# A change to a kernel

A Trainium2 kernel in raw Bass for eight cores. Each change is traced through the code before it is run; then its result is given, and at the end why.

## The inputs

From the reference program:

~~~python
D_MODEL = 2048
BATCH = 2
SEQ = 4096
DEPTH = 1
HEAD_DIM = 128
N_HEADS_DIL = 8
D_DIL = N_HEADS_DIL * HEAD_DIM
DIL_PATTERNS = ((128, 1), (512, 4), (2048, 16))
BLOCK = 128
N_GROUPS_SG = 4
SG_CHUNK = 128
SG_GROUP_DIM = 128
D_SG = N_GROUPS_SG * SG_GROUP_DIM
N_HEADS_MEM = 4
D_MEM_ATTN = N_HEADS_MEM * HEAD_DIM
N_MEM = 256
D_MIX = D_DIL + D_SG + D_MEM_ATTN
D_IN_PROJ = 3 * D_DIL + 2 * D_SG + D_MEM_ATTN
N_BUCKETS = 32
MAX_DISTANCE = 2048
D_FF = -(-(8 * D_MODEL) // (3 * 256)) * 256
DEEPNORM_ALPHA = (2 * DEPTH) ** 0.25
DEEPNORM_BETA = (8 * DEPTH) ** -0.25
LN_EPS = 1e-5
kernel_name = "hybrid_dilated_sgmlp_memxattn_deepnorm_block"
def setup_inputs(seed: int = 0) -> dict:
    key = jax.random.key(seed)
    ks = jax.random.split(key, 20)
    n = jax.random.normal
    f32 = jnp.float32
    return {
        "x": n(ks[0], (BATCH, SEQ, D_MODEL), f32),
        "mem": n(ks[1], (BATCH, N_MEM, D_MODEL), f32),
        "w_in": n(ks[2], (DEPTH, D_MODEL, D_IN_PROJ), f32) * D_MODEL ** -0.5,
        "rel_bias": n(ks[3], (N_BUCKETS, N_HEADS_DIL), f32) * 0.5,
        "sg_ln_g": 1.0 + 0.02 * n(ks[4], (DEPTH, D_SG), f32),
        "sg_ln_b": 0.02 * n(ks[5], (DEPTH, D_SG), f32),
        "w_spatial": n(ks[6], (DEPTH, N_GROUPS_SG, SG_CHUNK, SG_CHUNK), f32) * SG_CHUNK ** -0.5,
        "b_spatial": 1.0 + 0.02 * n(ks[7], (DEPTH, N_GROUPS_SG, SG_CHUNK), f32),
        "w_mem_kv": n(ks[8], (DEPTH, D_MODEL, 2 * D_MEM_ATTN), f32) * D_MODEL ** -0.5,
        "w_out": n(ks[9], (DEPTH, D_MIX, D_MODEL), f32) * (D_MIX ** -0.5 * DEEPNORM_BETA),
        "ln1_g": 1.0 + 0.02 * n(ks[10], (DEPTH, D_MODEL), f32),
        "ln1_b": 0.02 * n(ks[11], (DEPTH, D_MODEL), f32),
        "w_gate": n(ks[12], (DEPTH, D_MODEL, D_FF), f32) * D_MODEL ** -0.5,
        "w_up": n(ks[13], (DEPTH, D_MODEL, D_FF), f32) * D_MODEL ** -0.5,
        "w_down": n(ks[14], (DEPTH, D_FF, D_MODEL), f32) * (D_FF ** -0.5 * DEEPNORM_BETA),
        "ln2_g": 1.0 + 0.02 * n(ks[15], (DEPTH, D_MODEL), f32),
        "ln2_b": 0.02 * n(ks[16], (DEPTH, D_MODEL), f32),
    }
~~~

## The kernel

This version passes the check below. Parts that the changes do not touch are left out, as marked.

~~~python
import contextlib
import math
import numpy as np
import concourse.bass as bass
import concourse.mybir as mybir
from concourse.bass_utils import run_bass_kernel_spmd
F32 = mybir.dt.float32
BF16 = mybir.dt.bfloat16
AF = mybir.ActivationFunctionType
ALU = mybir.AluOpType
K = 1024
NF = 44
ALPHA = float(2.0 ** 0.25)
SCALE = float(128.0 ** -0.5)
# ... lines 15 to 21 left out
KA = list(range(8, 16)) + list(range(7))
KB = KA + [7]
# ... lines 24 to 27 left out
OWN_T = list(range(16, 24))
HALO_T = list(range(15, -1, -1))
V_ORDER = [(p, t) for p in range(4) for t in OWN_T] + [(p, t) for p in range(4) for t in HALO_T]
V_SEQ = {pt: n for n, pt in enumerate(V_ORDER)}
def head_units(h):
    units = [("r1", i) for i in range(4)] + [("r4", i) for i in range(4)] + [("r16", i) for i in range(4)]
# ... lines 34 to 51 stand in the diff
    for h in range(8):
        for u in head_units(h):
            key = (h,) + u
            if u[0] != "mem":
                st_of[key] = st_n % 2
                st_prev[key] = st_last.get(st_n % 2)
                st_last[st_n % 2] = key
                st_n += 1
            slots = []
            for _ in range(2 if u[0] == "mem" else 1):
                slots.append(pt_n % 4)
                pt_n += 1
            pt_of[key] = slots
            pt_prev[key] = [pt_last.get(s) for s in slots]
            for s in slots:
                pt_last[s] = key
# ... lines 68 to 70 left out
def build_program():
    nc = bass.Bass("TRN2", target_bir_lowering=False)
    def din(name, shape):
        return nc.dram_tensor(name, shape, F32, kind="ExternalInput")
# ... lines 75 to 113 left out
    ocatT = A("ocatT", [128, 16, 1024], BF16, 96 * K)
    ring = [A(f"ring{i}", [128, 16, 256], BF16, (128 + 8 * i) * K) for i in range(4)]
    def headset(b, off):
        return dict(QT=A(f"QT{b}", [128, 1024], BF16, off), Q16=A(f"QS{b}", [128, 16, 64], BF16, off + 2 * K),
                    KN=A(f"KN{b}", [128, 1536], BF16, off + 4 * K), KH=A(f"KH{b}", [128, 16, 128], BF16, off + 7 * K),
                    KO=A(f"KO{b}", [128, 16, 64], BF16, off + 11 * K))
# ... lines 120 to 126 left out
    acc = A("acc", [128, 2, 1024], F32, 187 * K)
# ... lines 128 to 155 left out
    woc = [A(f"woc{c}", [128, 16, 512], BF16, 16 * c * K) for c in range(4)]
# ... lines 157 to 181 left out
    def Yc(c):
        return Y0[:, :, :] if c == 0 else Y1[:, c - 1, :, :] if c < 5 else Y5[:, :, :]
    def Yt(c, t):
        return Yc(c)[:, t, :] if c < 6 else Yr[t % 4][:, (c - 6) * 256:(c - 5) * 256]
    def xtile(k, t):
        if t < 16:
# ... lines 188 to 195 stand in the diff
        return halo + own if h == 7 else own + halo
    def by_dve(name):
        if name[0] == "v":
            return V_SEQ[name[1:]] % 2 == 0
        if name[0] == "km":
            return name[1] % 2 == 0
        if name[0] == "vm":
            return name[2] % 2 == 0
        return name[0] in ("ko", "kh") and name[2] in ((0,) if name[0] == "ko" else (3, 1))
    with contextlib.ExitStack() as st:
# ... lines 206 to 208 left out
        full = [sem(f"full{b}") for b in range(8)]
# ... lines 210 to 229 left out
        rdm_ready, rden, normed = sem("rdm_ready"), sem("rden"), sem("normed")
        ln1_var, ln1_std, x1_piece, xb_piece = sem("ln1_var"), sem("ln1_std"), sem("x1_piece"), sem("xb_piece")
        ln2_var, ln2_std, y_piece = sem("ln2_var"), sem("ln2_std"), sem("y_piece")
        dve_step, act_step = sem("dve_step"), sem("act_step")
        PS = {}
        def bank(name):
            return psf[PS[name][0]]
        def wait_full(e, name):
            e.wait_ge(full[PS[name][0]], PS[name][1])
        def wait_free(e, name):
            e.wait_ge(free[PS[name][0]], PS[name][1])
        p_nth, p_n = {}, [0] * 4
        for h in range(8):
            for u in head_units(h):
# ... lines 244 to 247 left out
        with nc.Block() as block:
            @block.tensor
            def _(e):
                def begin(name):
                    n = len(PS)
                    PS[name] = (n % 8, n // 8 + 1)
                    if n >= 8:
                        e.wait_ge(free[n % 8], n // 8)
                    return psf[n % 8]
                GT = [(g, tb) for g in range(4) for tb in range(2)]
                for g, tb in GT:
                    begin(("u", g, tb))
                for s in range(9):
                    e.wait_ge(p0_in[s], 32)
                    if s < 8:
                        for k in KS[s]:
                            for g, tb in GT:
                                e.matmul(bank(("u", g, tb))[:, :], lhsT=uw[:, k, g * 128:(g + 1) * 128],
                                         rhs=xTo[:, k, tb * 512:(tb + 1) * 512], start=(k == 0), stop=False)
                    else:
                        for g, tb in GT:
                            for k in KS[s]:
                                ins = e.matmul(bank(("u", g, tb))[:, :], lhsT=uw[:, k, g * 128:(g + 1) * 128],
                                               rhs=xTo[:, k, tb * 512:(tb + 1) * 512], start=False, stop=(k == 15))
                            ins.then_inc(full[PS["u", g, tb][0]], 1)
                def group(name, lhs, rhs, width=512, n=16):
                    ps = begin(name)
                    for k in range(n):
                        ins = e.matmul(ps[:, 0:width], lhsT=lhs(k), rhs=rhs(k), start=(k == 0), stop=(k == n - 1))
                    ins.then_inc(full[PS[name][0]], 1)
                for pi in range(2):
# ... lines 279 to 281 left out
                    if pi == 0:
                        e.wait_ge(consts, 3)
                        for r in range(3):
                            ps = begin(("rel", r))
                            e.matmul(ps[:, 0:384], lhsT=relrep[:, :, :].rearrange("p a h -> p (a h)"), rhs=ohs[:, r, :],
                                     start=True, stop=True).then_inc(full[PS["rel", r][0]], 1)
                def v_group(p, t):
                    group(("v", p, t), lambda k: xtile(k, t), lambda k: ring[p][:, k, :], 256)
                def mix_group(i):
                    g, half = i // 2, i % 2
                    pv = begin(("mix", i))[:, :].rearrange("p (c i) -> p c i", i=128)
                    e.wait_ge(vln_ready, 4 * half + 4)
                    for ch in range(4):
                        ins = e.matmul(pv[:, ch, :], lhsT=vln[:, 4 * half + ch, g * 128:(g + 1) * 128], rhs=wsTm[:, g, :],
                                       start=True, stop=True)
                    ins.then_inc(full[PS["mix", i][0]], 1)
                for p in range(4):
# ... lines 299 to 301 left out
                    for j, t in enumerate(OWN_T):
# ... lines 303 to 331 left out
                def qk_feed(h):
                    e.wait_ge(ring_in[h % 2], 16 * (h // 2 + (2 if h % 2 == 0 else 3)))
                    sl = ring[h % 2]
                    for name in qk_names(h):
                        c0 = 0 if name[0] == "q" else 128
                        ps = begin(name)
                        for k in range(16):
                            rhs = xTh[:, name[2], k, :] if name[0] == "kh" else xTo[:, k, name[2] * 512:(name[2] + 1) * 512]
                            ins = e.matmul(ps[:, :], lhsT=sl[:, k, c0:c0 + 128], rhs=rhs, start=(k == 0), stop=(k == 15))
                            if k == 15:
                                ins.then_inc(full[PS[name][0]], 1)
                            yield
                def wo0_feed():
# ... lines 345 to 360 stand in the diff
                    if kind == "mem":
                        hm, tb = i // 2, i % 2
                        wait_free(e, ("qm", hm, tb))
                        if i == 0:
                            wait_free(e, ("km", 3))
                            wait_free(e, ("km", 2))
                        for m in range(2):
                            e.matmul(begin(("ms", i, m))[:, :], lhsT=KmT[:, hm, m * 128:(m + 1) * 128],
                                     rhs=ocatT[:, 12 + hm, tb * 512:(tb + 1) * 512],
# ... lines 370 to 378 stand in the diff
                        for j in range(4):
                            c = 4 * i + j
                            e.matmul(sh[:, j, :], lhsT=KH[:, c, :], rhs=Q16[:, c, :], start=True, stop=True)
                        for a in range(2):
                            c = 4 * i + 2 * a
                            ins = e.matmul(so[:, a, :], lhsT=KO[:, c:c + 2, :].rearrange("p c i -> p (c i)"),
                                           rhs=Q16[:, c:c + 2, :].rearrange("p c i -> p (c i)"), start=True, stop=True)
                    else:
                        sv = ps[:, :].rearrange("p (b t q) -> p b t q", b=2, t=2, q=128)
                        for blk in range(2):
                            n = 2 * i + blk if kind == "r1" else blk
                            if kind == "r1":
                                kcur, kprev = KN[:, 512 + 128 * n:640 + 128 * n], KN[:, 384 + 128 * n:512 + 128 * n]
                                qs = QT[:, 128 * n:128 * n + 128]
                            else:
                                kcur, kprev = cols(KN, i + 512 * (n + 1), 4, 128), cols(KN, i + 512 * n, 4, 128)
                                qs = cols(QT, i + 512 * n, 4, 128)
                            e.matmul(sv[:, blk, 0, :], lhsT=kcur, rhs=qs, start=True, stop=True)
                            ins = e.matmul(sv[:, blk, 1, :], lhsT=kprev, rhs=qs, start=True, stop=True)
                    ins.then_inc(full[PS["S", h, kind, i][0]], 1)
                def weighted(h, kind, i):
                    if kind == "mem":
                        hm = i // 2
                        pa, pb = pt_of[h, "mem", i]
                        bd, bn = begin(("md", i)), begin(("mn", i))
# ... lines 404 to 409 left out
                        e.matmul(bd[:, :], lhsT=vones[:, VOWN, :], rhs=pTt[pb][:, :], start=False,
                                 stop=True).then_inc(full[PS["md", i][0]], 1)
                        e.matmul(bn[:, :], lhsT=Vm[:, 0, hm * 128:(hm + 1) * 128], rhs=pTt[pa][:, :], start=True, stop=False)
                        e.matmul(bn[:, :], lhsT=Vm[:, 1, hm * 128:(hm + 1) * 128], rhs=pTt[pb][:, :], start=False,
                                 stop=True).then_inc(full[PS["mn", i][0]], 1)
# ... lines 415 to 417 left out
                    ps = begin(("pv", h, kind, i))
                    ov = ps[:, :].rearrange("p (a q) -> p a q", a=2)
                    if i == 0:
                        if kind == "r1":
# ... lines 422 to 427 left out
                    if kind == "r16":
# ... lines 429 to 436 left out
                        ins = e.matmul(ov[:, 1, :], lhsT=vones[:, V16A, :], rhs=pt[:, 0:256], start=False, stop=True)
                    else:
                        for blk in range(2):
                            if kind == "r1":
# ... lines 441 to 446 left out
                            num, den = ov[:, 0, blk * 128:(blk + 1) * 128], ov[:, 1, blk * 128:(blk + 1) * 128]
                            e.matmul(num, lhsT=Vt[:, vcur, :], rhs=pc, start=True, stop=False)
                            e.matmul(num, lhsT=Vt[:, vprev, :], rhs=pp, start=False, stop=True)
                            e.matmul(den, lhsT=vones[:, VOWN, :], rhs=pc, start=True, stop=False)
                            ins = e.matmul(den, lhsT=vones[:, valid, :], rhs=pp, start=False, stop=True)
# ... lines 452 to 472 stand in the diff
                                   start=(j == 0), stop=(j == 15))
                    if j == 15:
                        ins.then_inc(full[PS["wo", t, c][0]], 1)
                def transposes(t):
                    e.wait_ge(xb_piece, 3 * t + 3)
                    for half in range(2):
                        pb = begin(("tr", t, half))[:, :].bitcast(BF16)
                        for kk in range(8):
                            k = half * 8 + kk
                            ins = e.transpose(out=pb[:, kk * 128:(kk + 1) * 128], in_=xb[t % 2][:, k * 128:(k + 1) * 128],
                                              identity=identb[:, :])
# ... lines 484 to 491 stand in the diff
                        for c in range(1, 4):
                            e.wait_ge(wo_in[c], 32)
                            held[c] = begin(("wo", 0, c))
                            for j in range(15):
                                wo_mm(c, 0, held[c], j)
                        e.wait_ge(normed, 8)
                        wo_c0(0)
                        wo_mm(1, 0, held[1], 15)
                    else:
                        wo_c0(t)
                        ps = begin(("wo", t, 1))
                        for j in range(16):
                            wo_mm(1, t, ps, j)
                    if t >= 2:
                        transposes(t - 2)
                    for c in (2, 3):
                        if t == 0:
                            wo_mm(c, 0, held[c], 15)
                        else:
                            ps = begin(("wo", t, c))
                            for j in range(16):
                                wo_mm(c, t, ps, j)
                transposes(6)
                for n, (f, tb) in enumerate(GU_ORDER):
# ... lines 516 to 532 left out
            def _(e):
                steps = 0
                for g in range(4):
                    for tb in range(2):
                        name = ("u", g, tb)
                        wait_full(e, name)
                        e.activation(out=uT[:, g, tb * 512:(tb + 1) * 512], in_=bank(name)[:, :],
                                     func=AF.Gelu_apprx_tanh).then_inc(free[PS[name][0]], 1)
                for pi in range(2):
                    for t in range(8):
                        name = ("vg", pi, t)
                        wait_full(e, name)
                        e.activation(out=vg[:, t, pi * 256:(pi + 1) * 256], in_=bank(name)[:, 0:256],
                                     func=AF.Gelu_apprx_tanh).then_inc(free[PS[name][0]], 1)
                def v_evac(p, t):
# ... lines 548 to 554 left out
                    e.copy(out=vst[n % NVST][:, :], in_=bank(name)[:, 0:256]).then_inc(free[PS[name][0]], 1)
                for p in range(4):
                    for j, t in enumerate(OWN_T):
# ... lines 558 to 571 left out
                for h in (1, 3):
                    name = ("km", h)
                    wait_full(e, name)
                    e.copy(out=KmT[:, h, :], in_=bank(name)[:, 0:256]).then_inc(free[PS[name][0]], 1)
# ... lines 576 to 580 left out
                for pi in range(2):
                    name = ("vm", pi, 1)
                    wait_full(e, name)
                    e.copy(out=Vm[:, 1, pi * 256:(pi + 1) * 256], in_=bank(name)[:, 0:256]).then_inc(free[PS[name][0]], 1)
# ... lines 585 to 590 left out
                def qk_evac(name):
                    kind, h, tb = name
                    if kind != "q" and by_dve(name):
                        return
                    H = hs[h % 2]
                    ps = bank(name)
                    wait_full(e, name)
                    by_16 = ps[:, :].rearrange("p (i c) -> p c i", c=16)
                    if kind == "q":
                        e.mul(out=H["QT"][:, tb * 512:(tb + 1) * 512], in_=ps[:, :], mul=SCALE)
                        ins = e.mul(out=H["Q16"][:, :, 32 * tb:32 * tb + 32], in_=by_16, mul=SCALE)
                    elif kind == "ko":
                        e.copy(out=H["KN"][:, 512 + tb * 512:1024 + tb * 512], in_=ps[:, :])
                        ins = e.copy(out=H["KO"][:, :, 32 * tb:32 * tb + 32], in_=by_16)
                    else:
                        ins = e.copy(out=H["KH"][:, :, 32 * tb:32 * tb + 32], in_=by_16)
                    ins.then_inc(free[PS[name][0]], 1)
                def free_probabilities(key):
                    for was in pt_prev[key]:
                        if was is not None:
                            wait_full(e, ("mn", was[2]) if was[1] == "mem" else ("pv",) + was)
                def exps(h, kind, i):
                    key = (h, kind, i)
                    free_probabilities(key)
                    if kind == "mem":
                        for m in range(2):
                            name = ("ms", i, m)
                            wait_full(e, name)
                            e.activation(out=pTt[pt_of[key][m]][:, :], in_=bank(name)[:, :],
                                         func=AF.Exp).then_inc(free[PS[name][0]], 1)
                        return
                    s = pt_of[key][0]
                    if key == (0, "r1", 0):
                        for b in range(NVST):
                            e.wait_ge(vst_out[b], 16 * 8)
                    wait_free(e, ("S",) + key)
                    e.activation(out=pTt[s][:, :], in_=stt[st_of[key]][:, :], func=AF.Exp).then_inc(p_ready[s], 1)
                def weighted_evac(h, kind, i):
                    if kind == "mem":
                        wait_full(e, ("md", i))
                        if i >= 1:
                            wait_free(e, ("mn", i - 1))
                        e.activation(out=rdm[:, :], in_=bank(("md", i))[:, :], func=AF.Ln).then_inc(free[PS["md", i][0]], 1)
                        wait_free(e, ("md", i))
                        e.activation(out=rdm[:, :], in_=rdm[:, :], func=AF.Exp, scale=-1.0).then_inc(rdm_ready, 1)
                    elif kind == "r1" and i % 2 == 1:
                        name = ("pv", h, kind, i)
                        wait_full(e, name)
                        if h >= 1:
# ... lines 640 to 665 stand in the diff
                    for i, (cs, src) in enumerate(((slice(0, 512), xc0[:, t, :]), (slice(512, 1280), xr[t % 3][:, 0:768]),
                                                   (slice(1280, 2048), xr[t % 3][:, 768:1536]))):
                        e.wait_ge(x1_piece, 3 * t + i + 1)
                        e.copy(out=xb[t % 2][:, cs], in_=src).then_inc(xb_piece, 1)
                def transposed(t):
                    for half in range(2):
                        name = ("tr", t, half)
                        wait_full(e, name)
                        e.copy(out=x1T[:, half * 8:half * 8 + 8, t * 128:(t + 1) * 128],
                               in_=bank(name)[:, :].bitcast(BF16).rearrange("p (k d) -> p k d", d=128)).then_inc(free[PS[name][0]], 1)
# ... lines 676 to 685 left out
                for n, (f, tb) in enumerate(GU_ORDER):
# ... lines 687 to 690 left out
                    e.activation(out=sgt[tb][:, :], in_=bank(name)[:, :], func=AF.Silu).then_inc(free[PS[name][0]], 1)
# ... lines 692 to 697 left out
            def _(e):
                steps = 0
                e.memset(relx[32:33, :], -30000.0).then_inc(dve_step, 1)
                steps += 1
# ... lines 702 to 704 left out
                e.wait_ge(dve_step, steps)
# ... lines 706 to 709 left out
                for r in range(3):
                    name = ("rel", r)
                    wait_full(e, name)
                    e.tensor_copy(out=gsb[:, r, :], in_=bank(name)[:, 0:384]).then_inc(free[PS[name][0]], 1)
                def v_evac(p, t):
# ... lines 715 to 721 left out
                    e.tensor_copy(out=vst[n % NVST][:, :], in_=bank(name)[:, 0:256]).then_inc(free[PS[name][0]], 1)
                for p in range(4):
                    for j, t in enumerate(OWN_T):
                        v_evac(p, t)
                        if p < 2 and j % 2 == 1:
# ... lines 727 to 731 left out
                            steps += 1
                            e.wait_ge(dve_step, steps)
                            e.bn_aggr(out=mv[:, 0:2], in_=stats_b[:, c, :]).then_inc(dve_step, 1)
                            steps += 1
                            e.wait_ge(dve_step, steps)
# ... lines 737 to 740 left out
                            e.wait_ge(dve_step, steps)
# ... lines 742 to 744 left out
                            e.wait_ge(dve_step, steps)
# ... lines 746 to 765 left out
                for h in (0, 2):
                    name = ("km", h)
                    wait_full(e, name)
                    e.tensor_copy(out=KmT[:, h, :], in_=bank(name)[:, 0:256]).then_inc(free[PS[name][0]], 1)
                for t in HALO_T:
                    v_evac(1, t)
                for pi in range(2):
                    name = ("vm", pi, 0)
                    wait_full(e, name)
                    e.tensor_copy(out=Vm[:, 0, pi * 256:(pi + 1) * 256], in_=bank(name)[:, 0:256]).then_inc(free[PS[name][0]], 1)
# ... lines 776 to 780 left out
                def qk_evac(name):
                    kind, h, tb = name
                    if kind == "q" or not by_dve(name):
                        return
                    H = hs[h % 2]
                    ps = bank(name)
                    wait_full(e, name)
                    by_16 = ps[:, :].rearrange("p (i c) -> p c i", c=16)
                    if kind == "ko":
                        e.tensor_copy(out=H["KN"][:, 512 + tb * 512:1024 + tb * 512], in_=ps[:, :])
                        ins = e.tensor_copy(out=H["KO"][:, :, 32 * tb:32 * tb + 32], in_=by_16)
                    else:
                        if tb == 3:
                            e.tensor_copy(out=H["KN"][:, 0:512], in_=ps[:, :])
                        ins = e.tensor_copy(out=H["KH"][:, :, 32 * tb:32 * tb + 32], in_=by_16)
                    ins.then_inc(free[PS[name][0]], 1)
                def add_bias(h, kind, i):
                    if kind == "mem":
                        return
                    key = (h, kind, i)
                    name = ("S",) + key
                    if i == 0:
                        if kind == "r1":
                            e.wait_ge(t1_in, 16 * (h + 1))
                        elif kind == "r4":
                            e.wait_ge(t4_in, 16 * (h + 1))
                        else:
                            e.wait_ge(t16_in, 48 * (h + 1))
                    if key == (0, "r1", 0):
                        for b in range(NVST):
                            e.wait_ge(vst_out[b], 16 * 8)
                    wait_full(e, name)
                    was = st_prev[key]
                    if was is not None:
                        e.wait_ge(p_ready[pt_of[was][0]], p_nth[was])
                    s, ps = stt[st_of[key]], bank(name)
                    if kind == "r16":
                        e.tensor_tensor(out=s[:, 0:256].rearrange("p (j i) -> p j i", i=64),
                                        in0=ps[:, 0:256].rearrange("p (j i) -> p j i", i=64),
                                        in1=T16h[:, :].unsqueeze(1).broadcast_to([128, 4, 64]), op=ALU.add)
                        ins = e.tensor_tensor(out=s[:, 256:512].rearrange("p (a q) -> p a q", q=128),
                                              in0=ps[:, 256:512].rearrange("p (a q) -> p a q", q=128),
                                              in1=T16o[:, :].unsqueeze(1).broadcast_to([128, 2, 128]), op=ALU.add)
                    else:
                        T = T1 if kind == "r1" else T4
                        ins = e.tensor_tensor(out=s[:, :].rearrange("p (b j) -> p b j", b=2),
                                              in0=ps[:, :].rearrange("p (b j) -> p b j", b=2),
                                              in1=T[:, :].unsqueeze(1).broadcast_to([128, 2, 256]), op=ALU.add)
                    ins.then_inc(free[PS[name][0]], 1)
                def weighted_evac(h, kind, i):
                    if kind == "mem":
                        name = ("mn", i)
                        hm, tb = i // 2, i % 2
                        wait_full(e, name)
                        e.wait_ge(rdm_ready, i + 1)
                        e.tensor_tensor(out=ocatT[:, 12 + hm, tb * 512:(tb + 1) * 512], in0=bank(name)[:, :], in1=rdm[:, :],
                                        op=ALU.mult).then_inc(free[PS[name][0]], 1)
                        return
                    name = ("pv", h, kind, i)
                    ps = bank(name)
                    if kind == "r1":
                        if i % 2 == 1:
                            return
                        wait_full(e, name)
                        if h >= 1:
                            e.wait_ge(normed, h)
                        ins = e.tensor_copy(out=acc[:, :, 256 * i:256 * i + 256], in_=ps[:, :].rearrange("p (a q) -> p a q", a=2))
                    elif kind == "r4":
                        wait_full(e, name)
                        if i == 0:
                            wait_free(e, ("pv", h, "r1", 2))
                            wait_free(e, ("pv", h, "r1", 3))
                            wait_free(e, ("pv", h, "r1", 1))
                        to = acc[:, :, i:i + 4 * 255 + 1:4]
                        ins = e.tensor_tensor(out=to, in0=ps[:, :].rearrange("p (a q) -> p a q", a=2), in1=to, op=ALU.add)
                    else:
                        wait_full(e, name)
                        if i == 0:
                            wait_free(e, ("pv", h, "r4", 3))
                        to = acc[:, :, :].rearrange("p a (i c) -> p a c i", c=16)[:, :, 4 * i:4 * i + 4, :]
                        ins = e.tensor_tensor(out=to, in0=ps[:, :].rearrange("p (a c i) -> p a c i", a=2, i=64), in1=to, op=ALU.add)
                    ins.then_inc(free[PS[name][0]], 1)
                def head_norm(h):
                    e.wait_ge(rden, h + 1)
                    e.tensor_tensor(out=ocatT[:, h, :], in0=acc[:, 0, :], in1=acc[:, 1, :], op=ALU.mult).then_inc(normed, 1)
                def wo0_evac(t):
                    name = ("wo0", t)
                    wait_full(e, name)
                    if t == 0:
                        e.wait_ge(xc0_in, 16)
                    e.scalar_tensor_tensor(out=xc0[:, t, :], in0=xc0[:, t, :], scalar=ALPHA, in1=bank(name)[:, :],
# ... lines 872 to 896 stand in the diff
                    wait_full(e, name)
                    wait_free(e, ("wo0", t))
                    e.tensor_tensor(out=xc0[:, t, :], in0=bank(name)[:, :], in1=xc0[:, t, :],
                                    op=ALU.add).then_inc(free[PS[name][0]], 1)
                    wait_free(e, name)
                    e.bn_stats(out=stats_c[:, t, 0, :], in_=xc0[:, t, :])
                def wo_evac(t, c):
# ... lines 904 to 908 left out
                    e.scalar_tensor_tensor(out=ap, in0=ap, scalar=ALPHA, in1=bank(name)[:, :], op0=ALU.mult,
# ... lines 910 to 912 left out
                def ln1_norm(t, steps):
# ... lines 914 to 916 left out
                    steps += 1
                    e.wait_ge(dve_step, steps)
# ... lines 919 to 921 left out
                    for ap, cs in ((xc0[:, t, :], slice(0, 512)), (xr[t % 3][:, 0:768], slice(512, 1280)),
# ... lines 923 to 925 left out
                        steps += 1
                        e.wait_ge(dve_step, steps)
                        e.scalar_tensor_tensor(out=ap, in0=ap, scalar=mv[:, 2:3], in1=ln1b[:, cs], op0=ALU.mult,
                                               op1=ALU.add).then_inc(x1_piece, 1)
                    return steps
                for t in range(8):
                    wo0b_evac(t)
                    wo_evac(t, 1)
                    if t >= 1:
                        steps = ln1_norm(t - 1, steps)
                    wo_evac(t, 2)
                    wo_evac(t, 3).then_inc(dve_step, 1)
                    steps += 1
                    e.wait_ge(dve_step, steps)
                    e.bn_aggr(out=mv_c[:, t, 0:2], in_=stats_c[:, t, :, :].rearrange("p c s -> p (c s)")).then_inc(dve_step, 1)
                    steps += 1
                    e.wait_ge(dve_step, steps)
                    e.tensor_scalar_add(out=mv_c[:, t, 2:3], in0=mv_c[:, t, 1:2], scalar1=LN_EPS).then_inc(ln1_var, 1)
                steps = ln1_norm(7, steps)
                for f, tb in GU_ORDER:
# ... lines 946 to 948 left out
                    e.tensor_tensor(out=hT_ap(f, slice(tb * 512, (tb + 1) * 512)), in0=bank(name)[:, :], in1=sgt[tb][:, :],
                                    op=ALU.mult).then_inc(free[PS[name][0]], 1)
                def ln2_norm(t, steps):
# ... lines 952 to 954 left out
                    steps += 1
                    e.wait_ge(dve_step, steps)
                    if t == 0:
                        e.wait_ge(ln2_in, 32)
                    for ap, lo, n in ((Y1[:, :, t, :], 256, 4), (Y5[:, t:t + 1, :], 1280, 1), (Y0[:, t:t + 1, :], 0, 1),
# ... lines 960 to 964 left out
                        steps += 1
                        e.wait_ge(dve_step, steps)
# ... lines 967 to 969 left out
                for c, t in DN_ORDER:
# ... lines 971 to 981 left out
                    ins = e.bn_stats(out=stats_d[:, t, c, :], in_=ap)
                    if c == 7:
                        ins.then_inc(dve_step, 1)
                        steps += 1
                        e.wait_ge(dve_step, steps)
                        e.bn_aggr(out=mv_d[:, t, 0:2], in_=stats_d[:, t, :, :].rearrange("p c s -> p (c s)")).then_inc(dve_step, 1)
                        steps += 1
                        e.wait_ge(dve_step, steps)
                        e.tensor_scalar_add(out=mv_d[:, t, 2:3], in0=mv_d[:, t, 1:2], scalar1=LN_EPS).then_inc(ln2_var, 1)
                        if t >= 1:
                            steps = ln2_norm(t - 1, steps)
                steps = ln2_norm(7, steps)
            @block.gpsimd
            def _(e):
# ... lines 996 to 1038 left out
                for h in range(6):
                    wait_full(e, qk_names(h)[-1])
                    cast(ring[h % 2][:, :, :], piece(d_winqk, h + 2)).then_inc(ring_in[h % 2], 16)
                def load_wo(c):
                    v = d_wout.ap()[c].rearrange("p (k c) -> p k c", c=512)
                    for i in range(2):
                        cast(woc[c][:, 8 * i:8 * i + 8, :], v[:, 8 * i:8 * i + 8, :]).then_inc(wo_in[c], 16)
                wait_full(e, ("kh", 7, 0))
# ... lines 1047 to 1053 left out
                e.wait_ge(normed, 8)
# ... lines 1055 to 1076 left out
            def _(e):
# ... lines 1078 to 1121 left out
                for h in range(7):
                    wait_full(e, ("pv", h, "r1", 3))
                    load_V1(h + 1)
                    wait_full(e, ("pv", h, "r4", 3))
                    load_V4(h + 1)
                    wait_full(e, ("pv", h, "r16", 3))
                    load_V16(h + 1)
                wait_full(e, qk_names(7)[-1])
# ... lines 1130 to 1132 left out
                wait_full(e, ("S", 6, "r16", 3))
                load_xr(0)
                load_xr(1)
                e.wait_ge(normed, 8)
# ... lines 1137 to 1255 left out
~~~

## The check

Each version is built for the chip and then run in the instruction-level simulator with its race detector on. The run must end, and the outputs must be finite and agree with the reference within bounds. A version can fail by a data race, a semaphore race, a deadlock, NaN or inf, wrong values, a read of memory that it has not written, or a refusal by the build. The simulator fills memory that was never written with NaN and refuses most reads of bytes that still belong to an earlier tile.

## Change 1, to the kernel above

~~~diff
--- before.py
+++ after.py
@@ -34,18 +34,16 @@
     for j, i in enumerate(MEM_OF[h]):
         units.insert(6 + 4 * j, ("mem", i))
     return units
-def feed_plan(sizes, n):
-    left, pos, plan = sum(sizes), 0, []
-    ends = [sum(sizes[:g + 1]) for g in range(len(sizes))]
-    for i in range(n):
-        q = -(-left // (2 * (n - i)))
-        slots = []
-        for _ in range(2):
-            m = min(q, left)
-            slots.append((m, [g for g, e in enumerate(ends) if pos < e <= pos + m]))
-            pos, left = pos + m, left - m
-        plan.append(slots)
-    return plan
+LAG = 2
+SEQ = [(h,) + u for h in range(8) for u in head_units(h)]
+def feed_plan(groups, n):
+    left, pos, plan = len(groups), 0, []
+    end = {g: i for i, g in enumerate(groups)}
+    for i in range(2 * n):
+        m = -(-left // max(2 * n - 1 - i, 1))
+        plan.append((m, sorted((g for g, e in end.items() if pos <= e < pos + m), key=end.get)))
+        pos, left = pos + m, left - m
+    return [plan[2 * i:2 * i + 2] for i in range(n)]
 def unit_buffers():
     st_n = pt_n = 0
     st_of, pt_of, st_prev, pt_prev, st_last, pt_last = {}, {}, {}, {}, {}, {}
@@ -188,8 +186,16 @@
             return xTh[:, t // 4, k, (t % 4) * 128:(t % 4 + 1) * 128]
         return xTo[:, k, (t - 16) * 128:(t - 15) * 128]
     st_of, pt_of, st_prev, pt_prev = unit_buffers()
-    qk_plan = {h: feed_plan([16] * 8, len(head_units(h))) for h in range(7)}
-    wo_plan = feed_plan([15] * 8, 12)
+    plans = {h: feed_plan([g for g in range(8) for _ in range(16)], len(head_units(h))) for h in range(7)}
+    WO0 = [(t, k) for t in range(8) for k in KA if t >= 2 or k != 6]
+    plans[7] = feed_plan([t for t, k in WO0], 12)
+    def slots_of(n):
+        h = SEQ[n][0]
+        return plans[h][n - sum(len(head_units(x)) for x in range(h))]
+    def unit_index(n):
+        return n - sum(len(head_units(x)) for x in range(SEQ[n][0]))
+    def head_ends(n):
+        return n + 1 == len(SEQ) or SEQ[n + 1][0] != SEQ[n][0]
     def qk_names(h):
         own = [("q", h, 0), ("q", h, 1), ("ko", h, 0), ("ko", h, 1)]
         halo = [("kh", h, 3), ("kh", h, 2), ("kh", h, 1), ("kh", h, 0)]
@@ -345,16 +351,16 @@
                     e.wait_ge(wo_in[0], 32)
                     e.wait_ge(mixed, 8)
                     wait_free(e, ("mn", 7))
-                    for t in range(8):
-                        ps = begin(("wo0", t))
-                        for j, k in enumerate(KA):
-                            if t == 0 and k == 6:
-                                e.wait_ge(normed, 7)
-                            ins = e.matmul(ps[:, :], lhsT=ocatT[:, k, t * 128:(t + 1) * 128], rhs=woc[0][:, k, :],
-                                           start=(j == 0), stop=(j == 14))
-                            if j == 14:
-                                ins.then_inc(full[PS["wo0", t][0]], 1)
-                            yield
+                    for t, k in WO0:
+                        ps = begin(("wo0", t)) if k == KA[0] else bank(("wo0", t))
+                        stop = k == (6 if t >= 2 else 5)
+                        if t == 2 and k == 6:
+                            e.wait_ge(normed, 7)
+                        ins = e.matmul(ps[:, :], lhsT=ocatT[:, k, t * 128:(t + 1) * 128], rhs=woc[0][:, k, :],
+                                       start=(k == KA[0]), stop=stop)
+                        if stop:
+                            ins.then_inc(full[PS["wo0", t][0]], 1)
+                        yield
                 def scores(h, kind, i):
                     H = hs[h % 2]
                     QT, KN, Q16, KH, KO = H["QT"], H["KN"], H["Q16"], H["KH"], H["KO"]
@@ -370,9 +376,15 @@
                                      start=True, stop=True).then_inc(full[PS["ms", i, m][0]], 1)
                         return
                     ps = begin(("S", h, kind, i))
-                    if i == 0:
-                        for name in qk_names(h):
+                    if kind == "r1" and i == 0:
+                        for name in (("q", h, 0), ("ko", h, 0), ("kh", h, 3)):
                             wait_free(e, name)
+                    if kind == "r1" and i == 2:
+                        wait_free(e, ("q", h, 1))
+                        wait_free(e, ("ko", h, 1))
+                    if kind == "r16" and i == 0:
+                        for tb in range(3):
+                            wait_free(e, ("kh", h, tb))
                     if kind == "r16":
                         sh = ps[:, 0:256].rearrange("p (j i) -> p j i", i=64)
                         so = ps[:, 256:512].rearrange("p (a q) -> p a q", q=128)
@@ -452,21 +464,19 @@
                     ins.then_inc(full[PS["pv", h, kind, i][0]], 1)
                 for _ in qk_feed(0):
                     pass
-                for h in range(8):
-                    units = head_units(h)
-                    feed = qk_feed(h + 1) if h < 7 else wo0_feed()
-                    plan = qk_plan[h] if h < 7 else wo_plan
-                    for i, u in enumerate(units):
-                        scores(h, *u)
-                        for _ in range(plan[i][0][0]):
-                            next(feed, None)
-                        if i >= 1:
-                            weighted(h, *units[i - 1])
-                        for _ in range(plan[i][1][0]):
-                            next(feed, None)
-                    weighted(h, *units[-1])
-                    for _ in feed:
-                        pass
+                feed = None
+                for n, u in enumerate(SEQ):
+                    if unit_index(n) == 0:
+                        feed = qk_feed(u[0] + 1) if u[0] < 7 else wo0_feed()
+                    scores(*u)
+                    for _ in range(slots_of(n)[0][0]):
+                        next(feed, None)
+                    if n >= LAG:
+                        weighted(*SEQ[n - LAG])
+                    for _ in range(slots_of(n)[1][0]):
+                        next(feed, None)
+                for u in SEQ[-LAG:]:
+                    weighted(*u)
                 def wo_mm(c, t, ps, j):
                     k = KB[j]
                     ins = e.matmul(ps[:, :], lhsT=ocatT[:, k, t * 128:(t + 1) * 128], rhs=woc[c][:, k, :],
@@ -484,8 +494,10 @@
                         ins.then_inc(full[PS["tr", t, half][0]], 1)
                 def wo_c0(t):
                     ps = begin(("wo0b", t))
+                    if t < 2:
+                        e.matmul(ps[:, :], lhsT=ocatT[:, 6, t * 128:(t + 1) * 128], rhs=woc[0][:, 6, :], start=True, stop=False)
                     e.matmul(ps[:, :], lhsT=ocatT[:, 7, t * 128:(t + 1) * 128], rhs=woc[0][:, 7, :],
-                             start=True, stop=True).then_inc(full[PS["wo0b", t][0]], 1)
+                             start=(t >= 2), stop=True).then_inc(full[PS["wo0b", t][0]], 1)
                 for t in range(8):
                     if t == 0:
                         held = {}
@@ -640,26 +652,28 @@
                             e.wait_ge(normed, h)
                         e.copy(out=acc[:, :, 256 * i:256 * i + 256],
                                in_=bank(name)[:, :].rearrange("p (a q) -> p a q", a=2)).then_inc(free[PS[name][0]], 1)
+                def finish(n, steps):
+                    h = SEQ[n][0]
+                    weighted_evac(*SEQ[n])
+                    if head_ends(n):
+                        wait_free(e, ("pv", h, "r16", 3))
+                        e.activation(out=acc[:, 1, :], in_=acc[:, 1, :], func=AF.Ln).then_inc(act_step, 1)
+                        steps += 1
+                        e.wait_ge(act_step, steps)
+                        e.activation(out=acc[:, 1, :], in_=acc[:, 1, :], func=AF.Exp, scale=-1.0).then_inc(rden, 1)
+                    return steps
                 for name in qk_names(0):
                     qk_evac(name)
-                for h in range(8):
-                    units = head_units(h)
-                    for i, u in enumerate(units):
-                        exps(h, *u)
-                        if h < 7:
-                            for g in qk_plan[h][i][0][1]:
-                                qk_evac(qk_names(h + 1)[g])
-                        if i >= 1:
-                            weighted_evac(h, *units[i - 1])
-                        if h < 7:
-                            for g in qk_plan[h][i][1][1]:
-                                qk_evac(qk_names(h + 1)[g])
-                    weighted_evac(h, *units[-1])
-                    wait_free(e, ("pv", h, "r16", 3))
-                    e.activation(out=acc[:, 1, :], in_=acc[:, 1, :], func=AF.Ln).then_inc(act_step, 1)
-                    steps += 1
-                    e.wait_ge(act_step, steps)
-                    e.activation(out=acc[:, 1, :], in_=acc[:, 1, :], func=AF.Exp, scale=-1.0).then_inc(rden, 1)
+                for n, u in enumerate(SEQ):
+                    exps(*u)
+                    for s in range(2):
+                        if u[0] < 7:
+                            for g in slots_of(n)[s][1]:
+                                qk_evac(qk_names(u[0] + 1)[g])
+                        if s == 0 and n >= LAG:
+                            steps = finish(n - LAG, steps)
+                for n in range(len(SEQ) - LAG, len(SEQ)):
+                    steps = finish(n, steps)
                 def ln1_copies(t):
                     if t >= 2:
                         wait_full(e, ("tr", t - 2, 1))
@@ -872,25 +886,21 @@
                                            op0=ALU.mult, op1=ALU.add).then_inc(free[PS[name][0]], 1)
                 for name in qk_names(0):
                     qk_evac(name)
-                for h in range(8):
-                    units = head_units(h)
-                    for i, u in enumerate(units):
-                        add_bias(h, *u)
-                        if h > 0 and i == 1:
-                            head_norm(h - 1)
-                        for g in (qk_plan[h] if h < 7 else wo_plan)[i][0][1]:
+                for n, u in enumerate(SEQ):
+                    h = u[0]
+                    add_bias(*u)
+                    if h > 0 and unit_index(n) == LAG:
+                        head_norm(h - 1)
+                    for s in range(2):
+                        for g in slots_of(n)[s][1]:
                             if h < 7:
                                 qk_evac(qk_names(h + 1)[g])
                             else:
                                 wo0_evac(g)
-                        if i >= 1:
-                            weighted_evac(h, *units[i - 1])
-                        for g in (qk_plan[h] if h < 7 else wo_plan)[i][1][1]:
-                            if h < 7:
-                                qk_evac(qk_names(h + 1)[g])
-                            else:
-                                wo0_evac(g)
-                    weighted_evac(h, *units[-1])
+                        if s == 0 and n >= LAG:
+                            weighted_evac(*SEQ[n - LAG])
+                for u in SEQ[-LAG:]:
+                    weighted_evac(*u)
                 head_norm(7)
                 def wo0b_evac(t):
                     name = ("wo0b", t)
~~~

### Trace

**Step 1. Hunks, in order.**
1. New `LAG`, `SEQ` and a rewritten `feed_plan`, which now leaves the last slot empty.
2. `plans` replaces `qk_plan` and `wo_plan`. `WO0` omits `k == 6` for `t` 0 and 1. Helpers `slots_of`, `unit_index` and `head_ends` are added.
3. `wo0_feed`: the `normed` 7 wait moves to t=2, and the stop flag moves.
4. `scores`: the wait on all eight qk evacuations is split into three places.
5. PE loop: `weighted` lags two units and crosses heads; the drain of `feed` goes.
6. `wo_c0` gains a k=6 matmul for t<2.
7. ACT loop: `finish` with lag 2.
8. DVE loop: lag 2, with `head_norm` at unit index 2.

**Step 2. Does the new plan consume every feed step?** The draining `for _ in feed: pass` is gone. For n=12 and 128 steps, slot 0 has m=ceil(128/23)=6. At i=22 the divisor is max(1,1)=1, so m=left; at i=23, m=0. The total is exactly 128. The last `next` runs to the sixteenth matmul, whose `then_inc` precedes the `yield`. Each group's end index `e` satisfies `pos <= e < pos + m` for one slot only, so it is evacuated once. The wo plan has 118 entries (14+14+6·15), also fully spent. For n=13 or 14 the same divisor argument holds.

**Step 3. Do the split score waits cover every read?**
- r1 i=0,1: blocks 0 to 3 read QT[0:512] and KN[384:1024]. These come from q0, ko0 and kh3 (`KN[:, 0:512]` is written when `tb == 3`), all waited at r1 i=0.
- r1 i=2: block 4 reads KN[1024:1152] and QT[512:640]; q1 and ko1 are waited there.
- r4 reads all of KN and QT, and these waits precede it in the PE queue.
- r16 reads KH, KO and Q16. KO and Q16 come with the q and ko evacuations; kh 0 to 2 are waited at r16 i=0, and kh3 earlier.

`free` is incremented by the last write of each evacuation. No read is left uncovered.

**Step 4. Can evacuation of head h+1 overwrite a set still being read?** `hs[(h+1) % 2]` was head h−1's set. Its readers are `scores` matmuls, which PE still issues before head h's feed. The evacuation waits on `full` of a later matmul, and the Trainium skill's TensorE page says matmuls start and complete in program order. `weighted` reads none of QT, KN, KH, KO or Q16, so its added lag does not matter here.

**Step 5. Probability and score buffers under lag 2.** There are four `pTt` slots. For plain units, exps(n) waits for the pv of n−4. With one mem unit among n−2..n, two slots are used, so the owner is n−3. Mem inserts sit at 6 and 10, never two apart within a head. weighted(n−3) is issued at PE iteration n−1, before scores(n). Even an owner n−2 would not block, since scores(n) and weighted(n−2) do not wait on exps(n). `stt` has two slots: add_bias(n) waits `p_ready` of the earlier user, which ACT issues in an earlier iteration. This part holds, by `free_probabilities` and `st_prev`.

**Step 6. Does the eight-bank rotation deadlock?** Per iteration PE begins S (or two ms), at most about one feed group, and pv (or md and mn): at most about four. A qk group spans three or four slots. Begun at iteration n slot 1, it ends by n+2 slot 0, and no other feed group begins in between; S and pv in that span number at most about six. Its evacuation needs add_bias or exps of that iteration, whose scores PE has already issued. A pv begun in iteration n is evacuated in iteration n on ACT or DVE. In the mem case ACT's md needs mn(i−1), freed earlier, and DVE's mn needs `rdm_ready` from ACT's same iteration. There is no cycle.

**Step 7. Head boundary: acc, rden, normed.** Let s be the first unit of head h. At iteration s+1 DVE evacuates (h−1, r16, 3). ACT's `finish` waits `free` of it, then runs Ln and Exp, incrementing `rden` to h. At s+2 DVE runs add_bias, then `head_norm(h - 1)` waiting `rden` h, then weighted_evac of r1 0, which waits `normed` h. ACT's r1 1 evacuation, at s+3, also waits `normed` h. Putting head_norm at index 1 would have blocked; index LAG is after the needed evacuation. At the end, both tails finish before `head_norm(7)`, and `rden` reaches 8. The in-place Ln and Exp are separated by `act_step`. `head_ends` fires once per head.

**Step 8. The wo0 feed against lagged work.** It starts at head 7 unit 0 with `wait_free(e, ("mn", 7))`. `MEM_OF` is left out, but an insert at index 10 of a 14-unit head is weighted at index 12, still before head 7.

The plan's positions are 6, 12, 18, 23, 28, 33, 38, 43. Wo0 t=2, k=6 is index 42, in slot 7: unit 3 slot 1. There PE waits `normed` 7, set by DVE at unit 2 after add_bias of S(7, r1, 2), already issued. No cycle. For k up to 5, head_norm(5) precedes DVE evacuations in head 6 whose `free` PE has waited on.

**Step 9. xc0 arrival.** t=0 ends at index 13: slot 2, unit 1 slot 0. DVE then waits `xc0_in` 16 before its lagged weighted_evac. The load line is hidden, but SP's loop first needs `full` of ("pv", 6, "r16", 3), now issued at PE unit 1 after slot 0. Does that pv need a bank held by t0? Counting back from it: t1, S(7,r1,1), pv(6,r16,2), t0, S(7,r1,0), pv(6,r16,1), S(6,r16,3), then an item of head 6's end. t0 is four back, and the bank reused belongs to something DVE or ACT freed before unit 1. So pv completes, SP goes on, and DVE resumes.

**Step 10. Sums for t 0 and 1.** Wo0 covers 14 k values with stop at k=5. `wo_c0` adds k=6 with `start=True` and k=7 with `start=(t >= 2)`, False, in one fresh bank, after `normed` 8. The first matmul clears the written bits and the second adds. For t≥2, 15 plus 1 values. wo0b_evac adds the bank to xc0 without ALPHA, so all sixteen appear once. All operands are of kinds already used.

**Step 11. Late overlays.** `load_xr(0)` waits S(6,r16,3), which now implies less weighted work; SP has, however, already waited pv(6,r16,3) in its loop. The reuse that waits for `normed` 8 comes after every pv. Ring reloads depend on qk groups only. Address lines and some load waits are hidden, so nothing is concluded from them. `SEQ` as a module name collides with nothing printed.

**Step 12. Weighing.** No fault was found. The riskiest new access is the narrower score wait over KN and KH, closed by `wait_free(e, ("kh", h, tb))` at r16, the three names at r1 i=0 and the q1 and ko1 waits at r1 i=2. The riskiest ordering, xc0 against the lagged pv, is closed by the bank count. The forecast is a pass, with the remaining doubt in the hidden load waits.

Verdict before the run: it passes the check (chance of passing: 82 in 100).

### Result

The version passed the check. It also gave the right result on a Trainium2 chip.

## Why change 1 passed

A near version deadlocked:

~~~text
DeadlockException: Deadlock detected!
simulate(): machine quiescent with 5 timeline(s) still parked — deadlock:
  Core 0: DVE waits for PE, PE waits for ACT, ACT waits for DVE.
  Core 0: DVE is stuck at I-14076 (EventSemaphore, just before kernel.py:839): full2 (Sem102) is 51 and must be >= 53. PE I-5210 (Matmult, kernel.py:410) would add 1, but comes 4 instructions after I-5206, where PE is stuck; 40 more instructions would add to it.
[cut]
~~~

From that version to this one:

~~~diff
--- before.py
+++ after.py
@@ -188,7 +188,6 @@
     st_of, pt_of, st_prev, pt_prev = unit_buffers()
     plans = {h: feed_plan([g for g in range(8) for _ in range(16)], len(head_units(h))) for h in range(7)}
-    WO0 = ([(t, j) for t in range(3) for j in range(14)] + [(t, 14) for t in range(3)]
-           + [(t, j) for t in range(3, 8) for j in range(15)])
-    plans[7] = feed_plan([t for t, j in WO0], 12)
+    WO0 = [(t, k) for t in range(8) for k in KA if t >= 2 or k != 6]
+    plans[7] = feed_plan([t for t, k in WO0], 12)
     def slots_of(n):
         h = SEQ[n][0]
@@ -353,12 +352,12 @@
                     e.wait_ge(mixed, 8)
                     wait_free(e, ("mn", 7))
-                    for t, j in WO0:
-                        ps = begin(("wo0", t)) if j == 0 else bank(("wo0", t))
-                        k = KA[j]
-                        if t == 0 and k == 6:
+                    for t, k in WO0:
+                        ps = begin(("wo0", t)) if k == KA[0] else bank(("wo0", t))
+                        stop = k == (6 if t >= 2 else 5)
+                        if t == 2 and k == 6:
                             e.wait_ge(normed, 7)
                         ins = e.matmul(ps[:, :], lhsT=ocatT[:, k, t * 128:(t + 1) * 128], rhs=woc[0][:, k, :],
-                                       start=(j == 0), stop=(j == 14))
-                        if j == 14:
+                                       start=(k == KA[0]), stop=stop)
+                        if stop:
                             ins.then_inc(full[PS["wo0", t][0]], 1)
                         yield
@@ -496,6 +495,8 @@
                 def wo_c0(t):
                     ps = begin(("wo0b", t))
+                    if t < 2:
+                        e.matmul(ps[:, :], lhsT=ocatT[:, 6, t * 128:(t + 1) * 128], rhs=woc[0][:, 6, :], start=True, stop=False)
                     e.matmul(ps[:, :], lhsT=ocatT[:, 7, t * 128:(t + 1) * 128], rhs=woc[0][:, 7, :],
-                             start=True, stop=True).then_inc(full[PS["wo0b", t][0]], 1)
+                             start=(t >= 2), stop=True).then_inc(full[PS["wo0b", t][0]], 1)
                 for t in range(8):
                     if t == 0:
~~~

The tight place is the eight-bank rotation during head 7. `begin` waits on `free[n % 8]`, so a wo0 group must be stopped and evacuated before the eighth later `begin`. This rule comes from the code.

From wo0 t=0 the begins are pv(6,r16,2), S(7,r1,1), wo0 t=1, pv(6,r16,3), S(7,r1,2), pv(7,r1,0), wo0 t=2 and S(7,r1,3). The eighth takes t=0's bank.

Here `stop = k == (6 if t >= 2 else 5)` ends t=0 at index 13, in unit 1's first slot. DVE can free the bank two units before S(7,r1,3). The omitted k=6 product is added in `wo_c0`, so the sum stays complete.

The near version put `(t, 14)` for three tiles after 42 other matmuls. t=0's last matmul, at index 42, came in unit 3's second slot, behind S(7,r1,3) on the same PE queue. PE would wait for a bank that only its own later matmul could release.

The message fits: full2 is 51 and needs 53, which leaves one count for t=0 and one for the S group. I-5210, four instructions past stuck I-5206, matches the last of an r1 or r4 score's four matmuls. The message names no unit; by the order of the begins, S(7,r1,3) is the group that takes t=0's bank again. It prints PE as waiting for ACT, although t=0's evacuator is DVE.

The trace in hindsight. The forecast was right. 

Step 6 came nearest the deciding risk, but its span count covers only qk groups; the trace never states how long wo0 t=0 may hold a bank before S(7,r1,3). Step 8 placed index 42 in unit 3's second slot and step 9 placed t=0's end at index 13; both recount correctly. Index 42 is now the end of t=2; the margin for t=0 follows from step 9's index 13. Step 9 used the bank count for a pv, not for that score group.

Steps 8, 9 and 11 rested partly on left-out lines: the mem inserts, the `xc0_in` load and the buffer addresses. The pass settles those in the simulator, and the correct chip result supports them for that run.

To carry over. When a change spreads or defers matmuls of an accumulation group within a fixed PSUM bank rotation, count the `begin` calls from the group's first matmul to its last. The evacuation must be reachable before the begin that takes the same bank again.
